# A change to a kernel

A Trainium2 kernel in Tile. Each change is traced through the code before it is run; then its result is given, and at the end why.

## The inputs

From the reference program:

~~~python
D_MODEL = 1024
BATCH = 1
SEQ = 1024
DEPTH = 1
GDN_HEADS = 4
GDN_HEAD_DIM = 128
GDN_WIDTH = GDN_HEADS * GDN_HEAD_DIM
GDN_CONV = 4
GDN_CHUNK = 64
DIL_HEADS = 8
DIL_HEAD_DIM = 64
DIL_WIDTH = DIL_HEADS * DIL_HEAD_DIM
DIL_PATTERNS = ((128, 1), (512, 4), (2048, 16))
BAND_BLOCK = 128
MIX_WIDTH = GDN_WIDTH + DIL_WIDTH
IN_COLS = 3 * GDN_WIDTH + GDN_WIDTH + 2 * GDN_HEADS + 3 * DIL_WIDTH
D_FF = 2816
FFN_CONV = 3
EPS = 1e-6
D_MIX = D_MODEL
D_A = D_MIX // 2
D_B = D_MIX - D_A
CHUNK = 128
H_A = 4
HD_A = D_A // H_A
H_B = 4
HD_B = D_B // H_B
CONV_W = 31
D_FF_2 = 4 * D_MODEL
IN_COLS_2 = 2 * D_A + 2 * D_B
_drawn_inputs = setup_inputs
def setup_inputs(seed=0):
    out = dict(first_inputs(seed))
    for name, value in second_inputs(seed + 1).items():
        if name != "x":
            out[name + "_2"] = value
    return out
def setup_inputs(seed=0):
    import zlib
    import numpy as np
    out = dict(_drawn_inputs(seed))
    spreads = {}
    factors = {'norm1_w': 3.159,
     'gdn_norm_w': 5.619,
     'norm2_w': 3.696,
     'sgu_ln_g_2': 4.012,
     'sgu_ln_b_2': 8.0,
     'conv_b_2': 3.793,
     'conv_ln_g_2': 2.751,
     'conv_ln_b_2': 7.267}
    for name, (base, spread) in spreads.items():
        noise = np.random.default_rng([zlib.crc32(name.encode()), seed]).standard_normal(out[name].shape)
        drawn = base * np.exp(spread * noise) if base else spread * noise
        out[name] = __import__('jax').numpy.asarray(drawn.astype(out[name].dtype))
    for name, factor in factors.items():
        out[name] = (out[name] * factor).astype(out[name].dtype)
    return out
~~~

## The kernel

This version passes the check below. Parts that the changes do not touch are left out, as marked.

~~~python
from collections import deque
from contextlib import ExitStack
import numpy as np
import concourse.bass as bass
import concourse.tile as tile
from concourse import mybir
from concourse._compat import with_exitstack
F32 = mybir.dt.float32
F32R = mybir.dt.float32r
BF16 = mybir.dt.bfloat16
AF = mybir.ActivationFunctionType
ALU = mybir.AluOpType
AX = mybir.AxisListType
P = 128
S = 1024
H = 512
D = 1024
NT = S // P
# ... lines 19 to 23 left out
NEG = -1.0e30
RWORDS = 28864
FWORDS = 20064
ROWS = [
# ... lines 28 to 32 left out
def shape_constants():
    i = np.arange(P)
    up = i[:, None] <= i[None, :]
    f = np.float32
    sq = [np.eye(P), up, np.repeat((i == P - 1)[:, None], P, 1)]
    for lv in range(7):
# ... lines 39 to 41 left out
        sq.append(-m.T.astype(f) if lv else m)
    diag = np.where(i[:, None] <= i[None, :], 0.0, NEG)
    prev = np.where(i[None, :] <= i[:, None], 0.0, NEG)
    back = i[None, :] - i[:, None]
    near = lambda lo, hi: (back >= lo) & (back <= hi)
    times = near(0, 64) * 1 + ((back >= 0) & (back % 2 == 0))
# ... lines 48 to 54 stand in the diff
    }
class Ev:
    def __init__(self):
        self.done, self.t = False, 0.0
    def set(self, t):
        self.done, self.t = True, t
def after(*evs):
    def cond():
        return max((e.t for e in evs), default=0.0) if all(e.done for e in evs) else -1.0
    return cond
class Task:
    def __init__(self, gen, prio, eng, t, seq):
        self.gen, self.prio, self.eng, self.t, self.seq = gen, prio, eng, t, seq
        self.cond = None
        self.done = Ev()
# ... lines 70 to 72 left out
class Weaver:
    LAT = {"PE": 200.0, "ACT": 140.0, "DVE": 130.0, "POOL": 80.0, "SP": 0.0}
# ... lines 75 to 81 left out
    STEP, SCP, WH = 2, 7, 7
    KP0, KP1, KP2, KP3 = 0, 0, 0, 3
    WIN, WINL, PW = 6000.0, 2500.0, 250.0
    def __init__(self):
        self.free = {k: 0.0 for k in self.LAT}
        self.tasks, self.seq = [], 0
        self.t, self.eng, self.end, self.hold = 0.0, None, None, False
    def spawn(self, gen, prio=5, eng="PE", t=None):
        self.seq += 1
        tk = Task(gen, prio, eng, self.ready() if t is None else t, self.seq)
        self.tasks.append(tk)
        return tk.done
    def ready(self, eng=None):
        if self.end is None:
            return self.t
        return self.end + self.LAT[self.eng] + (self.TOPE if eng == "PE" and self.eng in ("ACT", "DVE") else 0.0)
    def cost(self, eng, ns):
        if eng == "PE" and not self.warm:
            ns *= 2.0
        if self.eng is not None and eng != self.eng:
            self.t = max(self.t, self.ready(eng))
        start = max(self.free[eng], self.t)
        self.free[eng] = self.end = start + ns
        self.eng = eng
    def later(self, ns):
        self.t = self.ready() + ns
        self.eng, self.end = None, None
    def run(self):
        while self.tasks:
            now = self.free["PE"]
            best, key = None, None
            for tk in self.tasks:
# ... lines 114 to 119 left out
                st = max(t, self.free[tk.eng])
# ... lines 121 to 142 left out
class Ring:
    def __init__(self, slots):
        self.q = deque(slots)
    def get(self, eng):
        yield eng, lambda: self.q[0].t if self.q else -1.0
        return self.q.popleft()
    def put(self, slot, t):
        slot.t = t
        self.q.append(slot)
# ... lines 152 to 169 left out
        n, (_, b, x) = self.size(n), fit
# ... lines 171 to 194 left out
        self.hi, self.lo = (v3(b.ap, H) for b in bufs)
# ... lines 196 to 203 left out
def v3(ap, b):
    return ap.rearrange("p (a b) -> p a b", b=b)
class Prog(Weaver):
# ... lines 207 to 211 left out
    def dbg(self, name, ap, sl=None):
        if name in self.dump:
            self.nc.sync.dma_start(self.dump[name] if sl is None else self.dump[name][sl], ap)
    def mm(self, out, lhsT, rhs, start, stop, loose=False):
        n, m = cols(rhs), cols(lhsT)
        load = 112.0 if m > 64 else 56.0
        if rhs.dtype == F32:
            c = max(1.667 * n + 5.0, 2.0 * load)
        elif rhs.dtype == F32R:
            far = lhsT.ap[-1][0] > 1
            c = max(0.417 * n + 13.3, 240.0 if far else load)
        else:
            c = max(0.417 * n, 28.0)
        self.cost("PE", c)
        kw = {"skip_group_check": True} if loose else {}
        self.nc.tensor.matmul(out, lhsT, rhs, start=start, stop=stop, **kw)
# ... lines 228 to 238 left out
    def act(self, out, in_, func=AF.Copy, bias=None, scale=None, accum=None):
        kw = {}
        extra = 0.0
        if bias is not None:
            kw["bias"] = bias
            extra += 0.0 if isinstance(bias, float) else 93.0
        if scale is not None:
            kw["scale"] = scale
            extra += 0.0 if isinstance(scale, float) else 93.0
        if accum is not None:
            kw["accum_out"] = accum
            extra += 93.0
        self.cost("ACT", (52.0 if in_.space == bass.MemoryType.PSUM else 94.0) + 0.833 * cols(in_) + extra)
        self.nc.scalar.activation(out, in_, func, **kw)
    def tt(self, out, a, b, op):
        self.cost("DVE", 75.0 + 1.042 * cols(a))
        self.nc.vector.tensor_tensor(out, a, b, op)
    def ts(self, out, a, s1, op0, s2=None, op1=None):
        n = cols(a)
        self.cost("DVE", (189.0 + 0.521 * n) if n > 64 else (75.0 + 1.042 * n))
        if s2 is None:
            self.nc.vector.tensor_scalar(out, a, s1, None, op0)
        else:
            self.nc.vector.tensor_scalar(out, a, s1, s2, op0, op1)
    def stt(self, out, a, s, b, op0, op1):
        self.cost("DVE", 130.0 + 1.042 * cols(a))
        self.nc.vector.scalar_tensor_tensor(out, a, s, b, op0, op1)
    def vcopy(self, out, in_):
        self.cost("DVE", 75.0 + 1.042 * cols(in_))
        self.nc.vector.tensor_copy(out, in_)
    def ptt(self, out, a, b, op):
        self.cost("POOL", 75.0 + 2.25 * cols(a))
        self.nc.gpsimd.tensor_tensor(out, a, b, op)
    def dma(self, out, in_, nbytes=0):
        self.cost("SP", self.ISSUE)
# ... lines 274 to 279 stand in the diff
            t[0] += 1
        def go():
            fn()
            for t in toks:
                t[0] -= 1
            return
            yield
        return self.spawn(go(), prio, eng)
    def psum(self, name="ps"):
# ... lines 289 to 292 left out
        return self.ps.tile([P, H], F32, name="ps_" + name, tag="ps")
    def rstd(self, out, ss, scale):
        n = cols(ss)
        ms = self.sp.tile([P, 64], F32, name="ms", tag="ms")[:, :n]
        self.cost("POOL", 120.0 + 2.0 * n)
        self.nc.gpsimd.tensor_scalar(ms, ss, scale, EPS, ALU.mult, ALU.add)
        self.cost("POOL", 300.0 + 165.0 * n)
        self.nc.gpsimd.tensor_tensor(out, ms, self.nhalf.to_broadcast([P, n]), ALU.pow)
    def scal(self, name, n, bufs=4):
        return self.sp.tile([P, n], F32, name=name, tag="%s%d" % (name, n), bufs=bufs)
    def fring(self, n, words, kind="F"):
        b = [Buf(self.F if kind == "F" else self.R, words) for _ in range(n)]
# ... lines 305 to 309 left out
    def room(self, n, eng="SP", arena=None):
        arena = arena or self.F
        yield eng, lambda: 0.0 if arena.fits(n) else -1.0
        return Buf(arena, n)
# ... lines 314 to 317 left out
    def put(self, ring, slot):
        ring.put(slot, self.ready())
    def consts(self):
        nc, tc, a, ctx = self.nc, self.tc, self.a, self.ctx
        self.cp = cp = ctx.enter_context(tc.tile_pool(name="cst", bufs=1))
        self.ps = ctx.enter_context(tc.tile_pool(name="ps", bufs=8, space=bass.MemoryType.PSUM))
        self.sp = ctx.enter_context(tc.tile_pool(name="small", bufs=2))
        self.dr = ctx.enter_context(tc.tile_pool(name="dram", bufs=1, space=bass.MemoryType.DRAM))
# ... lines 326 to 337 left out
        self.band = cp.tile([P, 768], F32, name="band")
# ... lines 339 to 342 left out
    def consts2(self, ev):
        nc, a = self.nc, self.a
        nc.sync.dma_start(self.sqt[:, 1:10], a["c_sq"][:, P:10 * P].rearrange("p (m c) -> p m c", c=P))
        rows = sum(n for _, n in ROWS)
# ... lines 347 to 350 left out
        stg = yield from self.room(3 * P)
        st = v3(stg.ap, P)
        for g in range(3):
            top = min(P, rows - g * P)
            for name, n in ROWS:
                src = a[name]
                dims = " ".join("abcd"[:len(src.shape)])
                src = src.rearrange(dims + " -> (" + dims + ")").rearrange("(r c) -> r c", c=P)
                lo, hi = max(self.off[name], g * P), min(self.off[name] + n, (g + 1) * P)
                if lo < hi:
                    self.dma(st[lo - g * P:hi - g * P, g, :], src[lo - self.off[name]:hi - self.off[name], :])
        self.hold = True
        bs = yield from self.room(P)
        self.dma(bs.ap, a["c_band"][:, 768:896], 65536)
        self.dma(self.band, a["c_band"][:, 0:768], 393216)
        yield "PE", ev
        for g in range(3):
            top = min(P, rows - g * P)
            pt = self.psum("prow")
            self.tp(pt[:, :top], st[:top, g, :])
            self.act(self.pcol[:, g * P:g * P + top], pt[:, :top])
        self.act(self.maskb, bs.ap)
        self.act(self.identb, self.ident)
        bs.give()
# ... lines 375 to 378 left out
    def wstream(self, srcs, raw, hl, out, prio=0):
        for src in srcs:
            rs = yield from raw.get("SP")
            k, n = src.shape[0] // P, src.shape[1]
            rt = v3(rs.ap[:, :k * n], n)
            self.dma(rt, src.rearrange("(k p) n -> p k n", p=P), k * P * n * 4)
            yield "ACT"
            hs = yield from hl.get("ACT")
            hi, lo = (v3(x[:, :k * n], n) for x in self.halves(hs.ap))
            self.act(hi, rt)
            yield "DVE"
            self.tt(lo, rt, hi.bitcast(F32), ALU.subtract)
            self.put(raw, rs)
            hs.hi, hs.lo = hi, lo
            hs.t = self.ready()
# ... lines 394 to 397 left out
    def stream(self, srcs, raw, hl, prio=0):
        q = deque()
        self.spawn(self.wstream(list(srcs), raw, hl, q), prio=prio, eng="SP", t=0.0)
# ... lines 401 to 403 left out
        for _ in range(n):
            ws.append((yield from self.pop(q)))
        return ws
    def pop(self, q, eng="PE"):
        yield eng, lambda: q[0].t if q else -1.0
        return q.popleft()
    def bcast(self, src):
        b = Buf(self.F, D)
        if len(src.shape) == 1:
            src = src.rearrange("(o d) -> o d", o=1)
# ... lines 414 to 424 left out
    def norm_tok(self, x, y, j, wb, dst, r=None, prio=None):
# ... lines 426 to 428 left out
        self.task.prio = prio or self.task.prio
# ... lines 430 to 452 left out
    def norm_half(self, evs, ys, yr, name, dst):
        yield "PE", after(*evs)
        for k in range(KD):
# ... lines 456 to 462 left out
            for q, s in enumerate(ys):
                self.tp(pt[:, q * P:(q + 1) * P], s.ap[:, k * P:(k + 1) * P])
            hi, lo = p.hi[:, k % 4], p.lo[:, k % 4]
            self.act(hi, pt, AF.Copy, scale=w)
            self.stt(lo, pt, w, hi.bitcast(F32), ALU.mult, ALU.subtract)
            if k < KD - 1:
                self.hold = True
# ... lines 470 to 472 left out
    def piece(self):
        return Piece([Buf(self.R, 4 * H) for _ in range(2)])
    def hbuf(self):
        return [self.piece() for _ in range(2)]
    def gemm_fm(self, ps, w, c0, h, ks=range(KD)):
# ... lines 478 to 480 left out
    def gemm_tm(self, ps, ws, h, j, n0=0, n1=H, ks=None):
        kk = [(w, q) for w in ws for q in range(w.hi.shape[1])]
        ts = slice(j * P, (j + 1) * P)
# ... lines 484 to 488 left out
    def in_steps(self, mms):
        for k, m in enumerate(mms):
            m()
            if (k + 1) % int(self.STEP) == 0:
                self.hold = True
                yield "PE"
    def proj1(self):
        a, nc = self.a, self.nc
        w_in = a["w_in"][0]
# ... lines 498 to 504 stand in the diff
        srcs = [w_in[:, c:c + 256] for c in range(0, 1536, 256)]
        srcs += [w_in[k * 512:(k + 1) * 512, 1536:2056] for k in range(2)]
        srcs += [w_in[:, c:c + 256] for c in (2056, 2568, 2312, 2824, 3080, 3336)]
        xr = self.fring(8, D)
        hT = [self.hbuf() for _ in range(2)]
        hev = []
        wb = None
        for hf in range(2):
            evs = []
            for j in range(4):
                s = yield from xr.get("SP")
                i = 4 * hf + j
                self.dma(s.ap, a["x"][0, i * P:(i + 1) * P, :], 524288)
                e = Ev()
                e.set(self.ready())
# ... lines 520 to 523 left out
                self.hold = True
# ... lines 525 to 527 left out
        self.spawn(self.drain(xr, 8), prio=4, eng="SP")
        rawr, accr, vsr = (Ring([]) for _ in range(3))
        def rings():
            for r, n, w in ((rawr, 3, 1028), (accr, 2, S), (vsr, 2, S)):
                yield from self.more(r, n, w)
# ... lines 533 to 537 left out
        self.spawn(rings(), prio=4, eng="SP", t=0.0)
        self.spawn(rest(), prio=4, eng="SP", t=self.ready())
        posts, drains = [], []
        first = True
        for part in range(3):
            for blk in range(2):
# ... lines 544 to 547 left out
                got = {}
                for mm, hf in ((0, 0), (1, 0), (0, 1), (1, 1)) if first else ((0, 0), (0, 1), (1, 0), (1, 1)):
# ... lines 550 to 553 left out
                    h, rs = blk * 2 + mm, got[mm]
# ... lines 555 to 564 left out
                first = False
                self.put(hl, w)
        drains += [self.spawn(self.drain(r, n, evs=list(posts)), prio=4, eng="SP") for r, n in ((rawr, 3), (accr, 2), (vsr, 2))]
        zev = Ev()
        self.scalars = self.spawn(self.gdn_scalars(list(posts), zev), prio=3, eng="SP")
        ws = yield from self.pops(q, 2)
        for i in range(NT):
            for n0 in (0, 260):
                ps = self.psum("z")
                self.gemm_tm(ps, ws, hT[i // 4], i % 4, n0, n0 + 260)
                s = yield from st.get("PE")
                def out(s=s, ps=ps, n0=n0, i=i):
                    n = min(260, 512 - n0)
                    self.act(s.ap[:, :n], ps[:, :n], AF.Silu)
                    if n0:
                        self.act(self.ab[:, i], ps[:, 252:260])
                    self.dma(self.zd[i * P:(i + 1) * P, n0:n0 + n], s.ap[:, :n])
                    self.put(st, s)
                e = self.evac("ACT", out)
                self.hold = True
# ... lines 585 to 587 left out
        self.spawn(self.tell(zev, [e]), prio=3, eng="SP")
        drains.append(self.spawn(self.drain(raw, 1), prio=4, eng="SP"))
        self.spawn(self.drain(hl, 2), prio=4, eng="SP")
        self.gdnev = self.spawn(self.gdn(drains), prio=int(self.GP), eng="PE")
        for blk in range(2):
            posts = []
            self.task.prio = int((self.QP0, self.QP1)[blk])
            for part in range(2):
                w = yield from self.pop(q)
                for mm in range(2):
                    m = blk * 2 + mm
                    for hf in range(2):
                        ps = self.psum("dil")
                        yield from self.in_steps([lambda k=k: self.gemm_fm(ps, w, mm * P, hT[hf], (k,)) for k in range(KD)])
# ... lines 602 to 616 stand in the diff
            self.spawn(self.tell(self.qkev[blk], list(posts)), prio=4, eng="SP")
        posts = []
        self.task.prio = int(self.VP)
        for n0 in (0, 256):
            w = yield from self.pop(q)
            for i in range(NT):
                ps = self.psum("dv")
                yield from self.in_steps([lambda k=k: self.gemm_tm(ps, [w], hT[i // 4], i % 4, 0, 256, ks=(k,)) for k in range(KD)])
                s = yield from st.get("PE")
                def out(s=s, ps=ps, i=i, n0=n0):
                    self.act(s.ap[:, :256], ps[:, :256])
                    self.dma(self.vd[i * P:(i + 1) * P, n0:n0 + 256], s.ap[:, :256])
                    self.put(st, s)
                posts.append(self.evac("ACT", out))
                self.hold = True
# ... lines 632 to 636 left out
        for r, n in ((raw, 1), (hl, 1), (st, 2)):
            self.spawn(self.drain(r, n), prio=4, eng="SP")
        self.spawn(self.tell(self.vev, posts), prio=4, eng="SP")
        self.task.prio = 8
    @staticmethod
    def tell(ev, evs):
        yield "SP", after(*evs)
        ev.set(max(e.t for e in evs))
    def norm1(self, s, xr, junk, j, wb, dst, ev, prio):
        yield "ACT", ev
        r = yield from self.rms(s.ap, junk.ap)
        yield from self.norm_tok(s.ap, s.ap, j, wb, dst, r, prio)
        self.put(xr, s)
    def conv4(self, part, h, rs, rawr, accr, vsr, e):
        yield "DVE", after(e)
        m = part * 4 + h
# ... lines 653 to 664 left out
        dst = (self.qf, self.kf, self.vf)[part]
# ... lines 666 to 677 left out
    def gdn_scalars(self, evs, zev):
# ... lines 679 to 684 left out
        rs = tb.ap[:, 9 * NC4:9 * NC4 + 64].rearrange("p (h c) -> p h c", c=NT)
# ... lines 686 to 703 left out
        beta, xa, e, s, s2, acc, g, gc, gl, ngc = (col(n) for n in ("beta", "xa", "e", "s", "s2", "acc", "g", "gc", "gl", "ngc"))
# ... lines 705 to 757 left out
    def gdn_intra(self, c, t):
        gs = self.gs
        K, Q, V, X, KEM, AT, LT, U, T, GKM = t
        E = KEM
        HH = range(GH)
        for dst, src in ((K, self.kf), (Q, self.qf), (V, self.vf)):
# ... lines 764 to 784 left out
        self.at = nx
# ... lines 786 to 808 left out
        self.at = nx
# ... lines 810 to 840 left out
        if c:
            pw = self.ps4("w")
# ... lines 843 to 846 left out
    def gdn(self, drains):
        yield "PE", after(self.scalars, *drains)
        free, og, zr, sb = (Ring([]) for _ in range(4))
# ... lines 850 to 852 left out
        for sl in free.q:
            sl.ap = [v3(sl.buf.ap[:, j * 512:(j + 1) * 512], P) for j in range(10)]
        self.spawn(self.opiece(0, 0), prio=4, eng="SP")
# ... lines 856 to 867 left out
        self.spawn(feed(), prio=3, eng="SP")
# ... lines 869 to 871 left out
        for c in range(NT):
            yield "PE", after(done[c])
            Q, AT, KEM, WT, U, V = self.intra[c]
# ... lines 875 to 911 left out
    def gdn_out(self, c, po, o, og, z, zr):
# ... lines 913 to 915 left out
        so, ro = self.scal("so", 4), self.scal("ro", 4)
        self.act(osq, po, AF.Square)
        self.cost("DVE", 600.0)
        self.nc.vector.tensor_reduce(so, osq, AX.X, ALU.add)
        self.tt(so, so, gs["sqs2"][:, c], ALU.mult)
# ... lines 921 to 923 left out
        for h in range(GH):
            self.stt(ob[:, h], po[:, h], ro[:, h:h + 1], zz[:, h], ALU.mult, ALU.mult)
# ... lines 926 to 931 left out
        hi, lo = (x[:, :, (c % 4) * P:(c % 4 + 1) * P] for x in self.oT[c // 4][0])
        w = self.par("gdn_norm_w", 0)
        self.act(hi, pt, AF.Copy, scale=w)
        self.stt(lo, pt, w, hi.bitcast(F32), ALU.mult, ALU.subtract)
    def opiece(self, hf, n):
        bufs = []
        for _ in range(2):
            bufs.append((yield from self.room(4 * H, arena=self.R)))
        self.op[hf][n] = p = Piece(bufs)
        self.oT[hf][n] = p.hi, p.lo
    def dil(self):
        nc = self.nc
        self.rd = self.dr.tile([8, S], F32, name="rd")
        self.md = self.dr.tile([8, 16 * P], F32, name="md")
        self.mf = [self.dr.tile([8, S], F32, name="mf%d" % x) for x in range(2)]
        sta, mov = Ring([]), Ring([])
        sta.bufs, mov.bufs = [], []
        yield "SP", after(self.gmem)
        mb = yield from self.room(2 * P)
# ... lines 951 to 957 stand in the diff
            s = Slot(b.ap)
            s.buf = b
            self.spawn(self.dil_aug(s, ring, ring is mov), prio=4, eng="ACT")
        def memory():
            yield from unit(mov)
            yield from unit(sta)
            yield from self.opiece(1, 0)
            for r in (sta, mov, sta, sta):
                yield from unit(r)
            for hf in range(2):
                yield from self.opiece(hf, 1)
        self.spawn(memory(), prio=4, eng="SP")
# ... lines 970 to 978 stand in the diff
                yield "SP"
            yield "SP", after(*maxs)
            mb.give()
        self.spawn(scan(), prio=9, eng="SP")
        vr, ptr, stage, recr = (Ring([]) for _ in range(4))
        def fill():
            for r, n, w in ((vr, 2, 1536), (ptr, int(self.PTR), H), (stage, 2, S), (recr, 1, S), (vr, 2, 1536), (self.wraw, 2, D)):
                yield from self.more(r, n, w)
            self.filled.set(0.0)
        self.spawn(fill(), prio=4, eng="SP")
        V = {}
        def loadv(pr):
            for pat in (0, 1):
                s = yield from vr.get("SP")
                vt = v3(s.ap, 192)
                self.cost("POOL", 500.0)
                nc.gpsimd.memset(vt[:, :, 64:128], 1.0)
                for hh in range(2):
                    src = self.vd[:, (2 * pr + hh) * 64:(2 * pr + hh + 1) * 64]
                    o = vt[:, :, hh * 128:hh * 128 + 64]
                    if pat == 0:
                        self.dma(o, src.rearrange("(b j) c -> j b c", j=P), 262144)
                    else:
                        self.dma(o, src.rearrange("(m x) c -> m x c", x=8), 262144)
                e = Ev()
                e.set(self.ready())
                V[pr, pat] = (vt, s, e)
                self.hold = True
                yield "SP"
        def allv():
            yield "SP", after(self.vev)
            for pr in range(4):
                yield from loadv(pr)
            yield from self.drain(vr, 4)
# ... lines 1013 to 1028 stand in the diff
        fins, last = [], []
        for pr in range(4):
            den, ob = [], {}
            for hh in (1, 0):
                h = 2 * pr + hh
                yield "SP", after(self.vev)
                last = [self.spawn(self.dil_pv(pr, hh, box, here[h], bb.ap, V, vr, ptr, stage, ob, mov, sta), prio=5, eng="PE")]
                den += last
                self.hold = True
                yield "SP"
            fins.append(self.spawn(self.dil_fin(pr, ob, den, stage, recr), prio=4, eng="SP"))
        yield "SP", after(*last)
        bb.give()
        for r, n in ((sta, 2), (mov, 1), (ptr, int(self.PTR))):
            yield from self.drain(r, n)
        yield "SP", after(*fins)
        for r, n in ((stage, 2), (recr, 1)):
            yield from self.drain(r, n)
    def drain(self, ring, n, eng="SP", evs=()):
        yield eng, after(*evs)
        for _ in range(n):
            s = yield from ring.get(eng)
            s.buf.give()
    def more(self, ring, n, words, arena=None):
        if not hasattr(ring, "bufs"):
            ring.bufs = []
        for _ in range(n):
            b = yield from self.room(words, arena=arena)
            ring.bufs.append(b)
            s = Slot(b.ap)
# ... lines 1059 to 1099 stand in the diff
                    j = junk[:, o:o + n]
                    w = band[:, 256 + o:512 + o] if c >= 8 else band[:, 256 - n:256]
                    self.cost("DVE", 80.0 + 1.042 * n)
                    nc.vector.tensor_tensor_reduce(j, ps[:, o:o + n], w, 1.0, -3.0e38, ALU.add, ALU.max, mt[:, c:c + 1])
            evs.append(self.evac("DVE", go, prio=int(self.SCANP)))
        if h > self.SCANO:
            yield "PE", after(self.gdone[h - 1 - int(self.SCANO)])
        for g in range(4):
# ... lines 1108 to 1110 left out
            for b in (2 * g, 2 * g + 1):
                kw, n = slice(max(b - 1, 0) * P, (b + 1) * P), 256 if b else 128
                scores(ps[:, o:o + n], q.ap, slice(b * P, (b + 1) * P), lambda t: t[:, kw])
                todo.append((o, n, b))
# ... lines 1115 to 1130 stand in the diff
        self.put(sta, q)
        self.put(mov, k)
        yield "PE", after(*evs)
        pt = self.psum("mt")
        self.tp(pt[0:16, 0:P], mt)
# ... lines 1136 to 1150 stand in the diff
        self.act(s.ap[64:128, S:2 * S], flat(slice(64, 128)), AF.Copy, scale=0.0)
        for r in () if moving else (64, 96):
            yield "ACT"
            self.act(s.ap[r:r + 1, S:2 * S], flat(slice(r, r + 1)), AF.Identity, bias=1.0, scale=0.0)
        self.put(ring, s)
# ... lines 1156 to 1168 stand in the diff
        yield "PE", after(e)
        kn, kr, q = box.pop(h)
        QA, QB = (q.ap[:, j * S:(j + 1) * S] for j in range(2))
        def back(ring, s):
            if h == int(self.WH):
# ... lines 1174 to 1176 left out
        loaded = lambda pat: lambda: V[pr, pat][2].t if (pr, pat) in V else -1.0
        second = not hh
        vs = [slice(0, 128), slice(64, 192)][hh]
        O = [self.psum("O"), self.psum("O")]
        def scores(o, t, kw, qw):
            self.mm(o, t[:, kw], qw(QA), True, False, True)
            self.mm(o, t[0:97, S + kw.start:S + kw.stop], qw(QB[0:97]), False, True, True)
        work = [(0, g) for g in range(4)] + [(1, g) for g in range(4)]
        pend, begun = deque(), set()
        def pv(s, out, v, p):
            self.mm(out, v, p, s not in begun, True, True)
            begun.add(s)
        def emit_s(pat, g):
            sl = yield from ptr.get("PE")
            ps = self.psum("T")
            n = 384 if pat == 0 and g == 3 else 512
            for x in range(2):
                b = 2 * g + x
                if pat == 0:
                    qw = slice(b * P, min((b + 2) * P, S))
                    scores(ps[:, 256 * x:256 * x + qw.stop - qw.start], kn.ap, slice(b * P, (b + 1) * P), lambda t: t[:, qw])
                else:
                    r = g + 4 * x
                    scores(ps[:, 256 * x:256 * x + 256], kr.ap, slice(r * P, (r + 1) * P), lambda t: self.eights(t, g))
            if g == 3:
                back(sta, kr if pat else kn)
                if pat:
                    back(mov, q)
                elif h == int(self.WH):
                    self.spawn(self.weights(2), prio=4, eng="SP")
            def band():
                d = sl.ap[:, :n]
                if pat:
                    self.tt(d, ps, mk[:, 256:768], ALU.add)
                elif n == 512:
                    m = mk[:, 0:256].rearrange("p (o c) -> p o c", o=1).to_broadcast([P, 2, 256])
                    self.tt(v3(d, 256), v3(ps, 256), m, ALU.add)
                else:
                    self.tt(d[:, 0:256], ps[:, 0:256], mk[:, 0:256], ALU.add)
                    self.tt(d[:, 256:n], ps[:, 256:n], mk[:, 0:P], ALU.add)
                self.act(d, d, AF.Exp)
            return sl, self.evac("DVE", band)
        def emit_pv(pat, g, sl):
            vt = V[pr, pat][0]
            for x in range(2):
# ... lines 1222 to 1230 stand in the diff
                    pv(g // 2, out, vt[:, g + 4 * x, vs], v3(sl.ap[:, 256 * x:256 * x + 256], P))
            self.put(ptr, sl)
        LA = int(self.LA)
        for it in work[:LA]:
            pend.append((it, (yield from emit_s(*it))))
            self.hold = True
            yield "PE"
        for it in work[LA:] + [None] * LA:
            (pat, g), (sl, ev) = pend.popleft()
            if not g:
                self.hold = True
                yield "PE", loaded(pat)
            yield "PE", after(ev)
            emit_pv(pat, g, sl)
            if second and g == 3:
                self.put(vr, V[pr, pat][1])
            if it is not None:
                pend.append((it, (yield from emit_s(*it))))
            self.hold = True
            yield "PE"
        st = yield from stage.get("PE")
        to = st.ap.rearrange("p (a s x) -> p s a x", a=2, s=2)
        self.act(to[:, 0], v3(O[0], 256))
        self.vcopy(to[:, 1], v3(O[1], 256))
# ... lines 1255 to 1270 stand in the diff
            self.tt(rs.ap[w], ob[hh].ap[w], rs.ap[w], ALU.mult)
        for st in ob.values():
            self.put(stage, st)
        yield "ACT"
        for hf in range(2):
            hi, lo = (x[:, pr, :].rearrange("p (l r) -> p l r", r=8) for x in self.oT[hf][1])
            src = rs.ap.rearrange("p (r l) -> p l r", r=8)[:, 64 * hf:64 * hf + 64, :]
            self.act(hi, src)
            self.tt(lo, src, hi.bitcast(F32), ALU.subtract)
        self.put(recr, rs)
    def sources(self):
        a = self.a
        def out(w):
            return [w[r:r + 256, n:n + H] for b in (0, H) for n in (0, H) for r in (b, b + 256)]
# ... lines 1285 to 1313 left out
        for _ in range(n):
            yield from self.grow()
    def grow(self, eng="SP"):
# ... lines 1317 to 1324 left out
        for hf in range(2):
# ... lines 1326 to 1339 left out
        for hf in range(2):
# ... lines 1341 to 1373 left out
        self.hold = True
    def ffn(self, x, h, hev, nf, np_, up, mid, tail, last):
        G = {}
        self.gT = Ring([self.unit() for _ in range(2)])
        def tile(i, last_, todo):
            kk = [(g, w) for ws, gs in todo for g, w in zip(gs, ws)]
            ts = slice(i * P, (i + 1) * P)
            for n in (0, H):
                ps = self.psum("dn")
                for q, (g, w) in enumerate(kk):
                    self.mm3(ps, g.hi[:, ts], g.lo[:, ts], w.hi[:, 0, n:n + H], w.lo[:, 0, n:n + H], q == 0, q == len(kk) - 1)
                e = self.evac("DVE", lambda xs=x[i][:, n:n + H], ps=ps: self.tt(xs, xs, ps, ALU.add))
                if n and last_:
                    last(i, after(e))
                self.hold = True
                yield "PE"
# ... lines 1390 to 1417 left out
        first = 2 // np_
        ws = yield from self.pops(self.wq, 2)
        for hf in range(2):
# ... lines 1421 to 1467 left out
    def split(self, g, src, lo=0, hi=S, hf=None):
# ... lines 1469 to 1489 left out
        self.spawn(fill(), prio=4, eng="SP")
        self.spawn(units(), prio=4, eng="SP")
# ... lines 1492 to 1497 left out
        def conv3(f, evs, g, hf=None):
# ... lines 1499 to 1584 left out
    def sgu_setup(self):
        a, nc = self.a, self.nc
        got = []
        for _ in range(4):
# ... lines 1589 to 1609 left out
        one = yield from self.cone.get("ACT")
# ... lines 1611 to 1620 left out
        for lo, hi in cuts:
# ... lines 1622 to 1661 left out
        self.act(y, pb, AF.Silu, scale=self.par("conv_ln_g_2", m), bias=self.par("conv_ln_b_2", m))
        yield "ACT", after(self.lnev)
        hi, lo = (t[:, m] for t in self.oT[hf][1])
# ... lines 1665 to 1679 left out
        self.spawn(self.more(sig, 2, H), prio=4, eng="SP")
        self.cdone = [[Ev() for _ in range(4)] for _ in range(2)]
        W = {}
        for m, hf in ((0, 0), (1, 0), (0, 1), (1, 1), (2, 0), (2, 1), (3, 0), (3, 1)):
# ... lines 1684 to 1714 left out
    def block2(self, h, hev):
# ... lines 1716 to 1718 left out
        for _ in range(8):
# ... lines 1720 to 1724 left out
        self.spawn(self.more(tmp, 1, H), prio=4, eng="SP")
# ... lines 1726 to 1775 left out
        for hf in range(2):
# ... lines 1777 to 1791 left out
        for hf in range(2):
            self.op[hf][1] = self.piece()
            self.oT[hf][1] = (self.op[hf][1].hi, self.op[hf][1].lo)
        for _ in range(2):
# ... lines 1796 to 1808 left out
        for hf in range(2):
            self.spawn(reload(hf), prio=4, eng="SP")
        def ready(ab, hf):
            return after(*self.cdone[hf]) if ab else after(*sev[hf])
        yr = Ring([])
        def more():
            yield "SP", lambda: 0.0 if len(xb) == NT else -1.0
            yield from self.more(yr, 6, D)
        self.spawn(more(), prio=4, eng="SP")
# ... lines 1818 to 1820 left out
        self.spawn(self.drain(yr, 3, evs=hev4[1]), prio=4, eng="SP")
        fw = self.bcast(a["final_g_2"])
        sqr = Ring([])
        self.spawn(self.more(sqr, 2, S), prio=4, eng="SP")
# ... lines 1825 to 1865 left out
        p.spawn(p.main(), prio=8, eng="SP")
# ... lines 1867 to 1892 left out
~~~

## The check

Each version is built for the chip and then run in the instruction-level simulator with its race detector on. The run must end, and the outputs must be finite and agree with the reference within bounds. A version can fail by a data race, a semaphore race, a deadlock, NaN or inf, wrong values, a read of memory that it has not written, or a refusal by the build. The simulator fills memory that was never written with NaN and refuses most reads of bytes that still belong to an earlier tile. Tile gives a tile its slot at its first write; tiles of one tag take their slots in the order in which the code first writes them, while other ready work may be reordered; a deadlock over slots is found when the kernel is built.

## Change 1, to the kernel above

~~~diff
--- before.py
+++ after.py
@@ -48,7 +48,9 @@
     own = np.where(times > 0, np.log(np.maximum(times, 1)), NEG)
     fore, aft = (np.where(near(*x), 0.0, NEG) for x in ((1, 64), (0, 63)))
     top = np.minimum(own, 0.0)
-    band = np.concatenate([prev.T, diag.T, top.T, fore.T, aft.T, top.T, diag, prev, own, aft, fore, own], 1)
+    turn = i.reshape(16, 8).T.reshape(-1)
+    band = np.concatenate([prev.T[turn], diag.T[turn], top.T, fore.T, aft.T, top.T,
+                           diag[:, turn], prev[:, turn], own, aft, fore, own], 1)
     return {
         "c_sq": np.concatenate([x.astype(f) for x in sq], 1),
         "c_band": band.astype(f),
@@ -274,6 +276,10 @@
         self.nc.sync.dma_start(out, in_)
         self.dmaq = max(self.dmaq, self.end + 650.0) + nbytes / 360.0
         self.end = self.dmaq + 900.0
+    def dma2(self, out, in_, nbytes=0):
+        self.cost("POOL", 800.0)
+        self.dq.dma_start(out, in_)
+        self.end += 1500.0 + nbytes / 200.0
     def evac(self, eng, fn, k=1, prio=1):
         toks = list(self.psq)[-k:]
         for t in toks:
@@ -498,7 +504,9 @@
         d = lambda name, r, c: self.dr.tile([r, c], F32, name=name)
         self.qf, self.kf, self.vf = d("qf", 512, S), d("kf", 512, S), d("vf", 512, S)
         self.zd, self.vd = d("zd", S, 512), d("vd", S, 512)
-        self.qk = [[d(n + p, 512, S) for p in ("h", "l")] for n in ("q", "k")]
+        self.qs = self.dr.tile([8, P, S], F32, name="qs")
+        self.kh = [self.dr.tile([8, P, S], F32, name="kh%d" % x) for x in range(2)]
+        self.kl = [d("kl%d" % x, 512, S) for x in range(2)]
         self.ab = self.cp.tile([P, NT, 8], F32, name="ab")
         self.ssq = self.cp.tile([P, 8, NT], F32, name="ssq")
         raw, hl, st = self.fring(2, 2080), self.fring(3, 4160, "R"), self.fring(2, 1040)
@@ -602,15 +610,42 @@
                         s = yield from st.get("PE")
                         def out(s=s, ps=ps, part=part, m=m, hf=hf):
                             hi, lo = (s.ap[:, x * H:(x + 1) * H].bitcast(F32R) for x in range(2))
-                            self.act(hi, ps, AF.Copy, scale=(0.125, 1.0)[part])
-                            if part:
+                            eights = lambda t: t.rearrange("p (b m r) -> p b r m", r=8, m=16)
+                            rows = lambda t: t.rearrange("p (b r m) -> p b r m", r=8, m=16)
+                            c = slice(hf * H, hf * H + H)
+                            if not part:
+                                self.act(rows(hi), eights(ps), AF.Copy, scale=0.125)
+                                self.stt(rows(lo), eights(ps), 0.125, rows(hi.bitcast(F32)), ALU.mult, ALU.subtract)
+                                for x in range(4):
+                                    w = slice(x // 2 * 64, x // 2 * 64 + 64)
+                                    o = x % 2
+                                    self.dma(self.qs[2 * m + x // 2, o * 64:o * 64 + 64, c], s.ap[w, o * H:o * H + H], 131072)
+                            else:
+                                self.act(hi, ps)
                                 self.tt(lo, ps, hi.bitcast(F32), ALU.subtract)
-                            else:
-                                self.stt(lo, ps, 0.125, hi.bitcast(F32), ALU.mult, ALU.subtract)
-                            for x, dst in enumerate(self.qk[part]):
-                                self.dma(dst[m * P:(m + 1) * P, hf * H:(hf + 1) * H], s.ap[:, x * H:(x + 1) * H], 262144)
+                                for x in range(4):
+                                    w = slice(x // 2 * 64, x // 2 * 64 + 64)
+                                    o = x % 2
+                                    self.dma(self.kh[0][2 * m + x // 2, o * 64:o * 64 + 64, c], s.ap[w, 0:H], 131072)
+                                self.dma(self.kl[0][m * P:(m + 1) * P, c], s.ap[:, H:2 * H], 262144)
+                            self.put(st, s)
+                        def turned(s, ps=ps, m=m, hf=hf):
+                            hi, lo = (s.ap[:, x * H:(x + 1) * H].bitcast(F32R) for x in range(2))
+                            eights = lambda t: t.rearrange("p (m r) -> p r m", r=8)
+                            rows = lambda t: t.rearrange("p (r m) -> p r m", r=8)
+                            part = lambda t: t.rearrange("p (r m) -> p r m", r=8)[:, :, hf * 64:hf * 64 + 64]
+                            self.act(rows(hi), eights(ps))
+                            self.tt(rows(lo), eights(ps), rows(hi.bitcast(F32)), ALU.subtract)
+                            for x in range(4):
+                                w = slice(x // 2 * 64, x // 2 * 64 + 64)
+                                o = x % 2
+                                self.dma(part(self.kh[1][2 * m + x // 2, o * 64:o * 64 + 64, :]), rows(s.ap[w, 0:H]), 131072)
+                            self.dma(part(self.kl[1][m * P:(m + 1) * P, :]), rows(s.ap[:, H:2 * H]), 262144)
                             self.put(st, s)
                         posts.append(self.evac("ACT", out))
+                        if part:
+                            s = yield from st.get("PE")
+                            posts.append(self.evac("ACT", lambda s=s, f=turned: f(s)))
                         self.hold = True
                         yield "PE"
                 self.put(hl, w)
@@ -951,7 +986,9 @@
         M = v3(mb.ap, P)
         bb = yield from self.room(768)
         self.dma(bb.ap, self.a["c_band"][:, 768:1536], 393216)
-        scans, maxs, got = [[], []], [Ev(), Ev()], Ev()
+        scans, maxs = [[], []], [Ev(), Ev()]
+        mine = [Ev() for _ in range(8)]
+        self.dq = self.nc.gpsimd
         def unit(ring):
             b = yield from self.room(2 * S, arena=self.R)
             ring.bufs.append(b)
@@ -970,9 +1007,10 @@
         def scan():
             for n, h in enumerate(range(8)):
                 yield "SP", after(self.qkev[h // 4])
+                q = yield from sta.get("SP")
                 k = yield from mov.get("SP")
-                q = yield from sta.get("SP")
-                scans[h // 4].append(self.spawn(self.dil_scan(h, k, q, mov, sta, M, got if h == 7 else None), prio=int(self.SCP), eng="SP"))
+                scans[h // 4].append(self.spawn(self.dil_scan(h, k, q, mov, sta, M, mine[h]), prio=int(self.SCP), eng="SP"))
+                yield "SP", after(mine[h])
                 if n % 4 == 3:
                     self.spawn(self.dil_max(M, h // 4, after(*scans[h // 4]), maxs[h // 4]), prio=6, eng="DVE")
                 self.hold = True
@@ -1013,16 +1051,18 @@
         self.spawn(allv(), prio=6, eng="SP")
         box, here = {}, [Ev() for _ in range(8)]
         def load():
-            yield "SP", after(got)
+            yield "SP", after(mine[7])
             for h in (1, 0, 3, 2, 5, 4, 7, 6):
                 box[h] = []
                 for r in (sta, sta, mov):
                     box[h].append((yield from r.get("SP")))
                 kn, kr, q = box[h]
                 self.dil_fetch(1, h, kn)
-                e = self.spawn(self.dil_turn(kn, lambda kr=kr: kr), prio=4, eng="ACT")
                 self.dil_fetch(0, h, q)
-                self.spawn(self.dil_rows(h, q, after(e, maxs[h // 4]), here[h]), prio=4, eng="SP")
+                self.dil_fetch(2, h, kr)
+                e = Ev()
+                e.set(self.ready())
+                self.spawn(self.dil_rows(h, q, after(e, maxs[h // 4]), here[h]), prio=4, eng="POOL")
                 self.hold = True
                 yield "SP"
         self.spawn(load(), prio=4, eng="SP")
@@ -1059,41 +1099,49 @@
             s.buf = b
             self.put(ring, s)
     def dil_fetch(self, x, h, s):
-        r = slice(h * 64, h * 64 + 64)
-        hi, lo = (d[r, :] for d in self.qk[x])
         A, B = (s.ap[:, j * S:(j + 1) * S].bitcast(F32) for j in range(2))
-        for o, i in ((A[0:64], hi), (A[64:128], (lo, hi)[x]), (B[0:64], (hi, lo)[x])):
-            self.dma(o, i, 262144)
+        hi = (self.qs, *self.kh)[x][h]
+        lo = self.kl[x - 1][h * 64:h * 64 + 64, :] if x else hi[0:64]
+        self.dma(A, hi, 524288)
+        self.dma(B[0:64], lo, 524288)
     def dil_turn(self, a, other):
         yield "ACT", lambda: 0.0 if other() else -1.0
         b = other()
-        turn = lambda t: t.rearrange("p (m r) -> p r m", r=8)
         for o, n in ((0, P), (S, 64)):
-            self.act(v3(b.ap[:n, o:o + S], P), turn(a.ap[:n, o:o + S].bitcast(F32)))
+            src = a.ap[:n, o:o + S].bitcast(F32).rearrange("p (b r m) -> p r b m", r=8, m=16)
+            self.act(b.ap[:n, o:o + S].rearrange("p (r b m) -> p r b m", r=8, m=16), src)
     def dil_rows(self, h, q, cond, done):
-        yield "SP", cond
+        yield "POOL", cond
         for r, d in zip((64, 96), self.mf):
-            self.dma(q.ap[r:r + 1, S:2 * S].bitcast(F32), d[h:h + 1, :])
+            self.dma2(q.ap[r:r + 1, S:2 * S].bitcast(F32), d[h:h + 1, :])
         done.set(self.ready())
-    def dil_scan(self, h, k, q, mov, sta, M, got):
+    def dil_scan(self, h, k, q, mov, sta, M, mine):
         nc = self.nc
         self.dil_fetch(0, h, q)
+        landed = self.ready()
+        self.hold = True
+        yield "SP"
         self.dil_fetch(1, h, k)
-        landed = self.ready()
-        KA, KB = (k.ap[:, j * S:(j + 1) * S] for j in range(2))
-        other = []
+        first = Ev()
+        first.set(self.ready())
+        self.hold = True
+        yield "SP"
+        other, more = [], []
+        turn = self.spawn(self.dil_turn(q, lambda: other and other[0]), prio=4, eng="ACT", t=landed)
         def room():
-            other.append((yield from sta.get("ACT")))
-            if got:
-                got.set(self.ready())
-        turn = self.spawn(self.dil_turn(q, lambda: other and other[0]), prio=4, eng="ACT", t=landed)
-        self.spawn(room(), prio=4, eng="ACT", t=0.0)
+            other.append((yield from sta.get("SP")))
+            k = yield from mov.get("SP")
+            self.dil_fetch(2, h, k)
+            more.append(k)
+            mine.set(self.t)
+        second = self.spawn(room(), prio=4, eng="SP", t=0.0)
+        yield "PE", after(first)
         band, junk = self.band, self.djunk
         mt = self.scal("mt", 16, 3)
         evs = []
         def scores(o, t, qw, kw):
-            self.mm(o, t[:, qw], kw(KA), True, False)
-            self.mm(o, t[0:97, S + qw.start:S + qw.stop], kw(KB[0:97]), False, True)
+            self.mm(o, t[:, qw], kw(k.ap[:, 0:S]), True, False)
+            self.mm(o, t[0:97, S + qw.start:S + qw.stop], kw(k.ap[0:97, S:2 * S]), False, True)
         def top(ps, todo):
             def go():
                 for o, n, c in todo:
@@ -1115,16 +1163,18 @@
                 o += n
             top(ps, todo)
             self.hold = True
-        yield "PE", after(turn)
+        self.put(mov, k)
+        yield "PE", after(turn, second)
         self.put(sta, q)
-        q = other[0]
+        q, k = other[0], more[0]
         self.hold = True
+        pair = lambda t, g: t.rearrange("p (a g m) -> p g a m", a=2, g=4)[:, g]
         for g in range(4):
             yield "PE", after(*evs[-2:-1])
             ps = self.psum("S8")
             for x in range(2):
                 r = g + 4 * x
-                scores(ps[:, x * 256:x * 256 + 256], q.ap, slice(r * P, (r + 1) * P), lambda t: self.eights(t, g))
+                scores(ps[:, x * 256:x * 256 + 256], q.ap, slice(r * P, (r + 1) * P), lambda t: pair(t, g))
             top(ps, [(x * 256, 256, 8 + g + 4 * x) for x in range(2)])
             if g < 3:
                 self.hold = True
@@ -1136,15 +1186,16 @@
         yield "ACT"
         t = self.sp.tile([16, P], F32, name="mtt", tag="mtt", bufs=1)
         self.act(t, pt[0:16, 0:P])
-        self.dma(self.md[h:h + 1, :].rearrange("o (x j) -> (o x) j", j=P), t)
-        yield "SP"
+        yield "POOL"
+        self.dma2(self.md[h:h + 1, :].rearrange("o (x j) -> (o x) j", j=P), t)
+        yield "POOL"
         b = slice(8 * h, 8 * h + 8)
         src = self.md[h].rearrange("(x j) -> x j", j=P)
-        self.dma(M[b, 0, :], src[0:8])
-        self.dma(M[b, 1, :].rearrange("b (x m) -> b x m", m=16), src[8:16].rearrange("x (b m) -> b x m", m=16))
+        self.dma2(M[b, 0, :], src[0:8])
+        self.dma2(M[b, 1, :].rearrange("b (x m) -> b x m", m=16), src[8:16].rearrange("x (b m) -> b x m", m=16))
     @staticmethod
     def eights(t, g):
-        return t.rearrange("p (m a g) -> p g a m", a=2, g=4)[:, g]
+        return t.rearrange("p (b a g m) -> p g a b m", a=2, g=4, m=16)[:, g]
     def dil_aug(self, s, ring, moving):
         flat = lambda a: self.sqt[a, 2:10].rearrange("p a b -> p (a b)")
         yield "ACT"
@@ -1156,13 +1207,13 @@
     def dil_max(self, M, g, ev, done):
         yield "DVE", ev
         n = slice(32 * g, 32 * g + 32)
-        a8 = M[n, 0, :].rearrange("p (m x) -> p x m", x=8)
-        self.tt(a8, a8, M[n, 1, :].rearrange("p (x m) -> p x m", m=16), ALU.max)
+        self.tt(M[n, 0, :], M[n, 0, :], M[n, 1, :], ALU.max)
         hi, lo = (M[n, x, :].bitcast(F32R) for x in (1, 0))
         self.act(hi, M[n, 0, :], AF.Copy, scale=-1.0)
         self.stt(lo, M[n, 0, :], -1.0, M[n, 1, :], ALU.mult, ALU.subtract)
+        yield "POOL"
         for x, d in enumerate(self.mf):
-            self.dma(d.rearrange("h (b j) -> (h b) j", j=P)[n], M[n, 1 - x, :])
+            self.dma2(d.rearrange("h (b j) -> (h b) j", j=P)[n], M[n, 1 - x, :])
         done.set(self.ready())
     def dil_pv(self, pr, hh, box, e, mk, V, vr, ptr, stage, ob, mov, sta):
         h = 2 * pr + hh
@@ -1222,9 +1273,9 @@
                 if pat == 0:
                     b = 2 * g + x
                     n = 256 if b < 7 else 128
-                    pw = sl.ap[:, 256 * x:256 * x + n].rearrange("p (l a s b) -> p s l a b", a=2, s=2, b=2)
+                    pw = sl.ap[:, 256 * x:256 * x + n].rearrange("p (q s c l) -> p s q c l", s=2, c=2, l=16)
                     for s in range(2):
-                        out = O[s].rearrange("p (a b l) -> p l a b", a=2, b=2)[:, 16 * b:16 * b + n // 8]
+                        out = O[s].rearrange("p (e h l) -> p h e l", e=4, l=16)[:, b:b + n // P]
                         pv(s, out, vt[:, b, vs], pw[:, s])
                 else:
                     out = O[g // 2].rearrange("p (a b l) -> p b a l", a=2, b=2)[:, g % 2]
@@ -1255,16 +1306,18 @@
         ob[hh] = st
         row = 64 if hh == 0 else 0
         dt = self.scal("den", 8)
-        self.dma(dt, st.ap[row:row + 1, :].rearrange("o (p j) -> o p j", j=8))
+        yield "POOL"
+        self.dma2(dt, st.ap[row:row + 1, :].rearrange("o (p j) -> o p j", j=8))
         yield "DVE"
         self.cost("DVE", 150.0)
         self.nc.vector.reciprocal(dt, dt)
-        self.dma(self.rd[h:h + 1, :].rearrange("o (p j) -> (o p) j", j=8), dt)
+        yield "POOL"
+        self.dma2(self.rd[h:h + 1, :].rearrange("o (p j) -> (o p) j", j=8), dt)
     def dil_fin(self, pr, ob, den, stage, recr):
-        yield "SP", after(*den)
-        rs = yield from recr.get("SP")
+        yield "POOL", after(*den)
+        rs = yield from recr.get("POOL")
         for hh in range(2):
-            self.dma(rs.ap[64 * hh:64 * hh + 64, :], self.rd[2 * pr + hh:2 * pr + hh + 1, :].to_broadcast([64, S]), 262144)
+            self.dma2(rs.ap[64 * hh:64 * hh + 64, :], self.rd[2 * pr + hh:2 * pr + hh + 1, :].to_broadcast([64, S]), 262144)
         yield "DVE"
         for hh in range(2):
             w = slice(64 * hh, 64 * hh + 64)
~~~

### Trace

1. Diff by hunk.
   - `shape_constants`: rows of `band` blocks 0 and 1, and columns of blocks 6 and 7, are permuted by `turn`. The result is `c_band`, 12 blocks of 128 columns.
   - `dma2`: DMA from the GpSimd queue through `self.dq`.
   - `proj1`: `qk` becomes DRAM `qs`, `kh[0..1]`, `kl[0..1]`. `out` is rewritten and `turned` added, with a second `st` slot and a second reader of `ps`.
   - `dil`: event `mine[h]`, `sta`/`mov` order, and `load` fetches `kr` instead of turning `kn`.
   - `dil_fetch`, `dil_turn`, `dil_rows`, `dil_scan`: new layouts and a second `mov` slot.
   - `eights`, `dil_max`, `pw`/`out` in `emit_pv`: new index order.
   - Several small DMAs move to `dma2`.

2. The permutation. `i.reshape(16, 8).T.reshape(-1)` gives `turn[16r+m] = 8m+r`: turn[0]=0, turn[1]=8, turn[15]=120, turn[16]=1, turn[127]=127. Query position 16r+m of a block therefore stands for token 8m+r.

3. Query store. `eights(ps)` in `out` splits 512 as (b 4, m 16, r 8) and yields b, r, m. `rows(hi)` takes (b r m). Token 128b+8m+r lands at 128b+16r+m, matching `turn`. `act` and `stt` each use three free dimensions within one 2 KiB bank. DMAs x=0..3 put the hi rows at 0:64 and the lo rows at 64:128 of `qs[2m + x//2]`, columns `c`. Fetching 0 gives A=[hi;lo], B=hi, as the removed tuple did.

4. Key store. `kh[0]` gets hi twice and `kl[0]` gets lo. In `turned`, 512 splits as (m 64, r 8) and goes to (r, 64·hf+m) of a 1024 row: hf=0 fills m 0..63, hf=1 fills 64..127. Both halves of every head are written, so fetch 2 reads no unwritten byte. Tile tracks these DRAM tiles, so fetches follow the stores.

5. Does the second `evac` read a PSUM tile already given away? `st.get("PE")` can yield between the two evacs, and the weaver's token for `ps` may reach zero. Data cannot be overwritten, since Tile's release depends on all accessors, `turned` included. A build-time slot cycle would need later tiles written ahead of it. The body of `psum` and the picker are left out, so this stays a small open risk.

6. Scan, natural pattern. Head 0, b=0: query columns 0:128 are turned and keys natural. Masks `prev.T[turn]`, `diag.T[turn]` have query rows turned and natural key columns, which agrees. Blocks 2 to 5 serve c >= 8 with natural residue positions.

7. Scan, residue pattern. `dil_turn` moves (b r m) to (r b m), so block r has query index 16b+m. `kh[1]` has key index 128r+m, and `pair` gives a, m with r=4a+g, 256 columns. For g=0: r=0 and 4; g=3: r=3 and 7. The union agrees with the old 256-wide shape.

8. Maxima. `mt` columns 0..7 transpose to rows in (r m) order. Rows 8..15 hold 16b+m and are placed at `M[b,1,16x+m]`. Both planes are (r m), so the plain max in `dil_max` is right, and `mf` comes out in the order of `q`.

9. PV, pattern 0. The score index is 128·qb+16r+l. `(q s c l)` makes r=4(q%2)+2s+c. The output view has column 128e+16h+l, with e=2a+c and h the block. For b=0 the order is h,a,c,l with 256/2=128 elements on both sides; for b=7 there are 64. Pattern 1 writes column 256a+128(g%2)+l, the same map. The shapes [2,4,16] and [4,2,16] differ, but score matmuls already pair a flat output with a multi-dimensional moving operand. `mk[:, 0:256]` is `diag[:, turn]`, `prev[:, turn]`, which agrees.

10. Rings. `scan` takes one `sta` and one `mov`, then waits on `mine[h]`. `room` takes the second of each. The first `mov` is put back after the natural pattern without needing the second, and `memory` supplies 2 `mov` and 3 `sta`. Before the next head starts its first gets, this head already has all its slots, so no circular hold forms. `load` waits for `mine[7]`.

11. GpSimd DMAs. None touches PSUM, none transposes, and there is no cast. `self.dq` is set in `dil` before its users are spawned. Waits come from Tile, so leaving the SP queue loses no order.

12. Who else reads the permuted blocks? `consts2` is untouched: `self.dma(bs.ap, a["c_band"][:, 768:896], 65536)`, then `self.act(self.maskb, bs.ap)`. Columns 768:896 are block 6. This was `diag`, natural, 0 for row <= column and `NEG` elsewhere. It is now `diag[:, turn]`. Column 1 used to admit rows 0..1 and now admits 0..8; column 15 admits 0..120; column 16 admits only 0..1 instead of 0..16.

13. Does `maskb` belong to the dilated part, where the turned order would be wanted? Its printed masking uses `band` in the scan and `mk` in `dil_pv`; neither names `maskb`. The `maskb` readers lie in omitted lines. It is built with `identb` in `consts2` and is a causal additive mask, which a token-ordered stage such as `gdn_intra` needs. `kf`, `qf`, `vf` keep natural order, as no hunk touches them. No other natural copy of `diag` remains in `c_band`.

14. Effect under that reading: causal entries are lost (column 16, rows 2..16) and future ones admitted (column 15, rows 16..120). The values are deterministic and memory is written. Future decay exponents would be positive. Overflow of the exponential is possible but not certain from the printed lines.

15. Weighing. The dilated rewrite is consistent throughout. The fault is the stale reader of block 6, met on every schedule. Its consumer is not printed, which leaves some room for a pass; overflow to inf and the slot question of step 5 come behind. The forecast is finite but wrong outputs, through a column-permuted causal mask in `maskb`.

Verdict before the run: it gives wrong values (chance of passing: 24 in 100).

### Result

The version was refused by the build.

~~~text
AssertionError: scalar_tensor_tensor: in0 lowers to [[512, 128], [128, 4], [1, 8], [8, 16]], which has 3 free dimensions of more than one element; the compiler back end takes at most two besides the partition dimension (contiguous dimensions merge: slice or rearrange the operand so that they do, or issue one scalar_tensor_tensor per outer index) (the compiler back end: "ScalarTensorTensor instruction requires 2D or 3D inputs")
  line 138, in run: r = next(tk.gen)
  line 288, in go: fn()
  line 618, in out: self.stt(rows(lo), eights(ps), 0.125, rows(hi.bitcast(F32)), ALU.mult, ALU.subtract)
  line 267, in stt: self.nc.vector.scalar_tensor_tensor(out, a, s, b, op0, op1)
~~~

## Trying a fix

The build refuses the query branch of `out`, at line 618. `eights(ps)` splits 512 columns as (b 4, m 16, r 8) and yields b, r, m, so in0 has steps 128, 1, 8 and counts 4, 8, 16. No neighbouring pair merges, which leaves three free dimensions where `scalar_tensor_tensor` takes two. Step 3 counted three and let them pass. The added `self.stt(rows(lo), eights(ps), ...)` sets it off. A repair needs one instruction per block b, with the stored order kept. The `act` before it went through, and `turned` uses two dimensions; no other printed `stt` has three. Step 12's stale reader would show next: `maskb` copies block 6, now `diag[:, turn]`, and its left-out readers likely want token order, so the copy there undoes the turn.

~~~diff
--- before.py
+++ after.py
@@ -376,5 +376,5 @@
             self.tp(pt[:, :top], st[:top, g, :])
             self.act(self.pcol[:, g * P:g * P + top], pt[:, :top])
-        self.act(self.maskb, bs.ap)
+        self.act(self.maskb.rearrange("p (m r) -> p m r", r=8), bs.ap.rearrange("p (r m) -> p m r", m=16))
         self.act(self.identb, self.ident)
         bs.give()
@@ -616,5 +616,8 @@
                             if not part:
                                 self.act(rows(hi), eights(ps), AF.Copy, scale=0.125)
-                                self.stt(rows(lo), eights(ps), 0.125, rows(hi.bitcast(F32)), ALU.mult, ALU.subtract)
+                                for b in range(4):
+                                    z = slice(b * P, (b + 1) * P)
+                                    src = ps[:, z].rearrange("p (m r) -> p r m", r=8)
+                                    self.stt(v3(lo[:, z], 16), src, 0.125, v3(hi[:, z].bitcast(F32), 16), ALU.mult, ALU.subtract)
                                 for x in range(4):
                                     w = slice(x // 2 * 64, x // 2 * 64 + 64)
~~~

Each of the four instructions reads [8, 16] with steps 1 and 8 and writes 128 contiguous columns, so in0 keeps two free dimensions and the values stay as meant. Column 8m+r of `maskb` now takes column 16r+m of the turned block, which is natural column 8m+r. Open risks are a later refusal of the new matmul views in `emit_pv`, the PSUM accounting around the second `evac`, and an unprinted reader of a moved layout. A pass is somewhat likelier than not. Chance of passing: 64 in 100.

The patched version passed the check.

The pass confirms that four `scalar_tensor_tensor` calls, one per block, cure the refusal for the check; nothing was run on a chip. One instruction becomes four on DVE, and the turned layout stays. A split by block b is one repair and not the only one, as the try said: for one r, the steps of b and m (128 and 8, with 16 values of m) merge in the input, so a split by r also keeps within two. The `maskb` hunk rests on a guess at left-out readers. No run tested it alone, so neither its need nor the fault behind it is proven. The slot question of step 5 stayed in the code and did not fail.

## Why change 1 failed

The deciding rule is the compiler back end's, as the message gives it: `scalar_tensor_tensor` takes at most two free dimensions of more than one element, after contiguous ones merge. The limit belongs to the instruction, since the `act` one line earlier has the same input pattern and was not refused. Before the change the removed `stt` read plain `ps`, whose columns are one contiguous run. The split changes no value: each block subtracts the same elements.

On a chip. The build refuses this version, so no program exists and nothing reaches a chip.

The trace in hindsight. The forecast was wrong at step 3: "`act` and `stt` each use three free dimensions within one 2 KiB bank." The dimensions were counted correctly, but only the bank was checked. Asking what that single call accepts would have shown the place.

Steps 12 to 14 named a second fault, a permuted block 6 feeding `maskb`. The build stopped first, so its effect was not run. The patched version restores token order there and passed, which fits the suspicion but does not prove it. Step 15 forecast wrong values from that fault, although a refusal precedes any execution.

The risk of step 5 remained in the patched version, which still calls `st.get` between two evacuations of one `ps`, and the check passed. Step 10 miscounted the slots: `memory` calls `unit(sta)` once and then loops over `(sta, mov, sta, sta)`, so it supplies 2 `mov` and 4 `sta`, not 3; the miscount has no part in the refusal. Step 15's "The dilated rewrite is consistent throughout" speaks of the layouts, which the patched version keeps; it says nothing of what the build accepts, and the refused `stt` belongs to that rewrite.

To carry over. When a change puts a rearranged view into an existing instruction, write each operand as step and count pairs, drop counts of one, merge what is contiguous, and check the remaining free dimensions against that instruction's own limit. `scalar_tensor_tensor` takes two besides the partition; the `activation` on the line before it passed the build with three.
